# A change to a kernel

A Trainium2 kernel in Tile for eight cores. Each change is traced through the code before it is run; then its result is given, and at the end why.

## The inputs

From the reference program:

~~~python
D_MODEL = 1024
BATCH = 1
SEQ = 1024
DEPTH = 1
CHUNK = 64
N_META = 16
D_MIX = D_MODEL
D_LRU = D_MIX // 2
D_ATT = D_MIX - D_LRU
N_ATT_HEADS = 4
ATT_VDIM = D_ATT // N_ATT_HEADS
ATT_QKDIM = ATT_VDIM // 2
D_QK = N_ATT_HEADS * 2 * ATT_QKDIM
ROT_DIM = ATT_QKDIM // 4
ROPE_THETA = 500000.0
N_LRU_BLOCKS = 8
LRU_BLOCK = D_LRU // N_LRU_BLOCKS
CONV_W = 4
LRU_C = 8.0
Q_BLOCK = 128
EPS = 1e-6
SUBLN_EPS = 1e-5
D_IN = 2 * D_QK + D_ATT + D_ATT + D_LRU + D_LRU
kernel_name = "hybrid_diffattn_rglru_meta_chunk_causal"
_first_inputs = setup_float32
_narrow_inputs = setup_float32
~~~

## The kernel

This version passes the check below.

~~~python
import numpy as np
import concourse.bass as bass
import concourse.tile as tile
from concourse import mybir
from concourse.libnrt import PhysicalAddress, get_dma_mask_from_physical, logical_to_physical_core_id
AF = mybir.ActivationFunctionType
OP = mybir.AluOpType
AX = mybir.AxisListType
BF = mybir.dt.bfloat16
F32 = mybir.dt.float32
EIGHT = ("core_a", "core_b", "hbm")
LAM_INIT = 0.2
EPS = 1e-6
SUBLN_EPS = 1e-5
T = 1040
H = 528
BIG = -1.0e30
def input_shard_spec():
    return {
        "x": (None, EIGHT, None),
        "conv_w": (None, None, EIGHT),
        "conv_b": (None, EIGHT),
        "w_rgate": (None, EIGHT, None, None),
        "b_rgate": (None, EIGHT),
        "w_igate": (None, EIGHT, None, None),
        "b_igate": (None, EIGHT),
        "lru_L": (None, EIGHT),
    }
def _bf16(a):
    import ml_dtypes
    return np.ascontiguousarray(np.asarray(a, np.float32).astype(ml_dtypes.bfloat16))
def _consts():
    c = np.zeros((128, 256), np.float32)
    c[:, 0:128] = np.eye(128)
    for b in (0, 64):
        for i in range(8):
            c[b + i + 8, 128 + b + i] = -1.0
            c[b + i, 128 + b + i + 8] = 1.0
    return c
def _mask_rows():
    m = np.zeros((32, T + 1024), np.float32)
    m[0, 0:T] = 1.0
    for j in range(8):
        m[1 + j, 16 + 128 * j + 64:16 + 128 * j + 128] = BIG
        m[1 + j, T + 128 * j:T + 128 * j + 64] = 1.0
    return m
def _rope_rows():
    pos = np.arange(T, dtype=np.float32)
    inv = np.power(np.float32(500000.0), -np.arange(0, 16, 2, dtype=np.float32) / np.float32(16))
    ang = pos[:, None] * inv[None, :].astype(np.float32)
    cos, sin = np.cos(ang).T, np.sin(ang).T
    return np.stack([np.concatenate([cos, cos]), np.concatenate([sin, sin])], axis=1)
def kernel(tc, ins, outs):
    nc = tc.nc
    groups = [list(range(8))]
    pid = nc.partition_id()
    head = pid // 2
    par = pid % 2
    cst = nc.inline_tensor(_bf16(_consts()), name="cst_tab")
    mask_d = nc.inline_tensor(_bf16(_mask_rows()), name="mask_tab")
    rope_d = nc.inline_tensor(_bf16(_rope_rows()), name="rope_tab")
    fac_d = nc.inline_tensor(np.array([[1.0, 0.0], [0.0, 1.0]], np.float32), name="fac_tab")
    x, out = ins["x"], outs[0]
    w_in, w_out = ins["w_in"], ins["w_out"]
    PE, ACT, DVE, POOL = mybir.EngineType.PE, mybir.EngineType.Activation, mybir.EngineType.DVE, mybir.EngineType.Pool
    with tc.sbuf_pool(name="sb", bufs=1) as sb, \
         tc.psum_pool(name="ps", bufs=1) as ps, \
         nc.allow_non_contiguous_dma(reason="small vectors"):
        order = tc.manual_schedule(engines={PE, ACT, DVE, POOL})
        order.__enter__()
        def S(shape, dt, name, bufs=None):
            if bufs is None:
                return sb.tile(shape, dt, name=name)
            return sb.tile(shape, dt, name=name, tag=name, bufs=bufs)
        def big(shape=(128, 1024), dt=F32):
            return ps.tile(list(shape), dt, name="big", tag="big", bufs=2)
        def gen(shape, dt=F32):
            return ps.tile(list(shape), dt, name="gen", tag="gen", bufs=4)
        x_nat = S([128, 1024], BF, "x_nat")
        nc.sync.dma_start(out=x_nat[:, 0:256], in_=x[0, :, 0:256])
        nw8 = S([8, 128], BF, "nw8")
        nc.sync.dma_start(out=nw8[:], in_=ins["norm_w"][0, :].rearrange("(k p) -> k p", p=128))
        nc.sync.dma_start(out=x_nat[:, 256:1024], in_=x[0, :, 256:1024])
        cc = S([128, 256], BF, "cc")
        ident, perm = cc[:, 0:128], cc[:, 128:256]
        ones = S([128, 128], BF, "ones")
        nc.gpsimd.memset(ones[:], 1.0)
        nc.gpsimd.affine_select(out=ident, in_=ones[:], pattern=[[1, 128]], compare_op=OP.is_equal, fill=0.0, base=0, channel_multiplier=-1)
        nc.scalar.preload_act_table_set("natural_log_exp_and_others")
        w3 = w_in[0, :, :].rearrange("(k p) c -> p k c", p=128)
        wl = S([128, 8, 128], BF, "wl")
        wqk = S([128, 8, 128], BF, "wqk")
        for ks_ in (slice(0, 4), slice(4, 8)):
            for b, (w, c) in enumerate(((wl, 2048), (wl, 2560), (wqk, 0), (wqk, 512))):
                e = nc.scalar if w is wl and ks_.start == 0 else nc.sync
                e.dma_start(out=w[:, ks_, 64 * (b % 2):64 * (b % 2) + 64], in_=w3[:, ks_, bass.ds(pid * 64 + c, 64)])
        xm = S([16, 1024], BF, "xm")
        nc.gpsimd.dma_start(out=xm[:], in_=ins["meta_tokens"][:, :])
        nwb = S([16, 1024], BF, "nwb")
        nc.gpsimd.dma_start(out=nwb[:], in_=ins["norm_w"][0:1, :].to_broadcast([16, 1024]))
        va = S([128, 8, 130], BF, "va")
        vo = S([128, 4, 2, 130], BF, "vo")
        nc.gpsimd.memset(vo[:, :, :, 128:130], 1.0)
        vm = S([128, 130], BF, "vm")
        nc.gpsimd.memset(vm[:], 0.0)
        nc.gpsimd.memset(vm[0:16, 128:129], 1.0)
        kmT = S([128, 128], BF, "kmT")
        nc.gpsimd.memset(kmT[:], 0.0)
        lxb = S([128, 3 + T], BF, "lxb")
        nc.gpsimd.memset(lxb[:, 0:3], 0.0)
        sr = S([12, 2, 64], BF, "sr")
        wri = S([128, 128], BF, "wri")
        rt = S([128, 2, T], BF, "rt")
        kqT = S([128, T + 1024], BF, "kqT")
        kT, qT = kqT[:, 0:T], kqT[:, T:T + 1024]
        fab = S([128, 2], F32, "fab")
        sw = S([128, 128], BF, "sw")
        wz = S([128, 512], BF, "wz")
        nc.vector.memset(wz[:], 1.0)
        wu = big()
        def warm(n):
            for j in range(n):
                nc.tensor.matmul(wu[:, 0:512], wz[:, 0:128], wz[:], start=True, stop=True)
        warm(4)
        nc.vector.memset(rt[:, 0, :], 1.0)
        nc.vector.memset(rt[:, 1, :], 0.0)
        eps_t = S([128, 3], F32, "eps_t")
        nc.vector.memset(eps_t[:, 0:1], EPS)
        nc.vector.memset(eps_t[:, 1:2], SUBLN_EPS)
        nc.vector.memset(eps_t[:, 2:3], 1e-36)
        nmz = S([128, 8, 128], BF, "nmz")
        junk = S([128, 1024], BF, "junk")
        junk2 = S([128, 512], BF, "junk2")
        pieces = ((0, 1), (1, 2), (3, 3), (6, 2))
        where = {k0 + j: (n, j) for n, (k0, kn) in enumerate(pieces) for j in range(kn)}
        uT = [S([128, kn, 128], BF, f"uT{i}") for i, (k0, kn) in enumerate(pieces)]
        ev = [S([128, 8, kn, 128], BF, f"ev{i}") for i, (k0, kn) in enumerate(pieces)]
        pn = gen([128, 8], BF)
        nc.tensor.transpose(pn[:], nw8[:], cc[0:8, 0:8])
        nwT = S([128, 8], F32, "nwT")
        nc.vector.tensor_copy(out=nwT[:], in_=pn[:])
        for i, (k0, kn) in enumerate(pieces):
            tp = gen([128, 3, 128], BF)
            for j in range(kn):
                k = k0 + j
                nc.tensor.transpose(tp[:, j, :], x_nat[:, 128 * k:128 * k + 128], ident)
            if i == 0:
                warm(1)
            for j in range(kn):
                k = k0 + j
                if k % 2 == 0:
                    nc.vector.tensor_scalar(out=uT[i][:, j, :], in0=tp[:, j, :], scalar1=nwT[:, k:k + 1], scalar2=None, op0=OP.mult)
                else:
                    nc.scalar.activation(out=uT[i][:, j, :], in_=tp[:, j, :], func=AF.Copy, scale=nwT[:, k:k + 1])
        st = S([128, 4], F32, "st")
        nc.scalar.activation(out=junk[:, 0:512], in_=x_nat[:, 0:512], func=AF.Square, accum_out=st[:, 0:1])
        nc.vector.tensor_tensor_reduce(out=junk2[:], in0=x_nat[:, 512:1024], in1=x_nat[:, 512:1024], scale=1.0, scalar=1024.0 * EPS,
                                       op0=OP.mult, op1=OP.add, accum_out=st[:, 1:2])
        nc.vector.tensor_tensor(out=st[:, 2:3], in0=st[:, 0:1], in1=st[:, 1:2], op=OP.add)
        nc.scalar.activation(out=st[:, 3:4], in_=st[:, 2:3], func=AF.Ln, scale=1.0 / 1024)
        nc.scalar.activation(out=st[:, 3:4], in_=st[:, 3:4], func=AF.Exp, scale=-0.5)
        rs = st[:, 3:4]
        rh = S([128, 2], BF, "rh")
        nc.vector.tensor_copy(out=rh[:, 0:1], in_=rs)
        nc.vector.tensor_tensor(out=rh[:, 1:2], in0=rs, in1=rh[:, 0:1], op=OP.subtract)
        rs5 = S([128, 1], F32, "rs5")
        nc.vector.tensor_scalar(out=rs5[:], in0=rs, scalar1=0.5, scalar2=None, op0=OP.mult)
        warm(3)
        rr = S([2, 128], BF, "rr")
        ra_rs = S([2, 8, 128], BF, "ra_rs")
        on64 = S([64, 128], F32, "on64")
        nc.vector.memset(on64[:], 1.0)
        on2 = S([2, 128], BF, "on2")
        nc.vector.memset(on2[:], 1.0)
        NP = len(pieces)
        pl = big()
        pk = big()
        def proj(k):
            n, j = where[k]
            for w, p in ((wl, pl), (wqk, pk)) if k < 7 else ((wqk, pk), (wl, pl)):
                for hf in range(2):
                    nc.tensor.matmul(p[:, 512 * hf:512 * hf + 512], w[:, k, :], ev[n][:, 4 * hf:4 * hf + 4, j, :], start=(k == 0), stop=(k == 7))
        def st_rr():
            ptr = gen([2, 128], BF)
            nc.tensor.transpose(ptr[:], rh[:], ident)
            nc.vector.tensor_copy(out=rr[:], in_=ptr[:])
        with tc.collective(replica_groups=groups, shared_outs=[e[:] for e in ev] + [ra_rs[:]], sems=NP + 1) as cl:
            for i in range(NP):
                inc = cl.remote_dma_broadcast_einops(ev[i][:], uT[i][:], remote_sem=cl.sems[i], repeat="R p k t -> S p R k t")
            nc.gpsimd.dma_start(out=sr[0:4, :, :], in_=ins["conv_w"][0, :, :].unsqueeze(1).to_broadcast([4, 2, 64]))
            for i, n in enumerate(("conv_b", "b_rgate", "b_igate", "lru_L", "lambda_q1", "lambda_q2", "lambda_k1", "lambda_k2")):
                nc.gpsimd.dma_start(out=sr[4 + i:5 + i, :, :], in_=ins[n][0:1, :].unsqueeze(1).to_broadcast([1, 2, 64]))
            for i in range(NP):
                cl.wait_inc(cl.sems[i], inc, acquire=[ev[i][:]])
                if i == 0:
                    proj(0)
                    st_rr()
                    incr = cl.remote_dma_broadcast_einops(ra_rs[:], rr[:], remote_sem=cl.sems[NP], repeat="R p t -> S p R t")
            cl.wait_inc(cl.sems[NP], incr, acquire=[ra_rs[:]])
        nc.sync.dma_start(out=perm, in_=cst[:, 128:256])
        nc.sync.dma_start(out=rt[0:16, :, :], in_=rope_d[:, :, :])
        nc.sync.dma_start(out=rt[64:80, :, :], in_=rope_d[:, :, :])
        nc.sync.dma_start(out=kqT[64:96, :], in_=mask_d[:, :])
        for i, n in enumerate(("w_rgate", "w_igate")):
            nc.sync.dma_start(out=wri[:, 64 * i:64 * i + 64], in_=ins[n][0, :, :, :].to_broadcast([2, 64, 64]))
        nc.vector.memset(kqT[96:128, :], 0.0)
        nc.gpsimd.memset(nmz[:], 0.0)
        wg = S([128, 8, 512], BF, "wg")
        wo = S([128, 8, 1024], BF, "wo")
        fw = S([128, 1024], BF, "fw")
        def st_meta():
            tpm = gen([128, 8, 16], BF)
            for k in range(8):
                nc.tensor.transpose(tpm[:, k, :], um[:, 128 * k:128 * k + 128], cc[0:16, 0:16])
            umT = S([128, 8, 16], BF, "umT")
            nc.vector.tensor_copy(out=umT[:], in_=tpm[:])
            return umT
        sm0 = S([16, 2], F32, "sm0")
        nc.scalar.activation(out=junk[0:16, :], in_=xm[:], func=AF.Square, accum_out=sm0[:, 0:1])
        nc.scalar.activation(out=sm0[:, 1:2], in_=sm0[:, 0:1], func=AF.Ln, scale=1.0 / 1024, bias=eps_t[0:16, 0:1])
        nc.scalar.activation(out=sm0[:, 1:2], in_=sm0[:, 1:2], func=AF.Exp, scale=-0.5)
        um = S([16, 1024], BF, "um")
        nc.vector.scalar_tensor_tensor(out=um[:], in0=xm[:], scalar=sm0[:, 1:2], in1=nwb[:], op0=OP.mult, op1=OP.mult)
        wv = S([128, 8, 512], BF, "wv")
        for k in (0, 4):
            nc.sync.dma_start(out=wv[:, k:k + 4, :], in_=w3[:, k:k + 4, 1024:1536])
        nc.sync.dma_start(out=fab[:], in_=fac_d[bass.ds(par, 1), :].to_broadcast([128, 2]))
        nc.sync.dma_start(out=sw[:], in_=ins["subln_w"][0:1, :].to_broadcast([128, 128]))
        for k in range(1, 4):
            proj(k)
        umT = st_meta()
        proj(4)
        proj(5)
        def proj_m(w):
            pt = gen([128, 16])
            for k in range(8):
                nc.tensor.matmul(pt[:], w[:, k, :], umT[:, k, :], start=(k == 0), stop=(k == 7))
            return pt
        pm = proj_m(wl)
        nc.vector.tensor_copy(out=lxb[0:64, 3:19], in_=pm[0:64, :])
        kq0 = S([128, T], BF, "kq0")
        pm = proj_m(wqk)
        nc.vector.tensor_copy(out=kq0[:, 0:16], in_=pm[:])
        rx = [gen([128, 512]) for hf in range(2)]
        for hf in range(2):
            nc.tensor.matmul(rx[hf][:], on2[:], ra_rs[:, 4 * hf:4 * hf + 4, :], start=True, stop=True)
        rxs = S([128, 1024], F32, "rxs")
        for hf in range(2):
            nc.scalar.activation(out=rxs[:, 512 * hf:512 * hf + 512], in_=rx[hf][:], func=AF.Copy)
        proj(6)
        psr = gen([128, 12])
        nc.tensor.matmul(psr[:], sr[:].rearrange("p a c -> p (a c)"), cc[0:12, 0:12], start=True, stop=True)
        svf = S([128, 12], F32, "svf")
        nc.vector.tensor_copy(out=svf[:], in_=psr[:])
        dg = S([64, 4, 64], BF, "dg")
        def st_dg(j):
            nc.gpsimd.tensor_scalar(out=dg[:, j, :], in0=cc[0:64, 0:64], scalar1=svf[0:64, j:j + 1], scalar2=None, op0=OP.mult)
        hb = S([128, 2], F32, "hb")
        nc.vector.tensor_scalar(out=hb[:], in0=svf[:, 5:7], scalar1=0.5, scalar2=None, op0=OP.mult)
        L = svf[:, 7:8]
        spt = S([128, 8], F32, "spt")
        nc.vector.scalar_tensor_tensor(out=spt[:, 0:1], in0=L, scalar=-1.0, in1=L, op0=OP.mult, op1=OP.min)
        nc.vector.tensor_scalar(out=spt[:, 5:6], in0=L, scalar1=-1.0, scalar2=0.0, op0=OP.mult, op1=OP.max)
        st_dg(0)
        st_dg(1)
        nc.scalar.activation(out=spt[:, 1:2], in_=spt[:, 0:1], func=AF.Exp)
        nc.gpsimd.tensor_scalar(out=spt[:, 2:3], in0=spt[:, 1:2], scalar1=1.0, scalar2=None, op0=OP.add)
        st_dg(2)
        st_dg(3)
        nc.scalar.activation(out=spt[:, 3:4], in_=spt[:, 2:3], func=AF.Ln)
        lpr = S([64, 2], F32, "lpr")
        nc.vector.tensor_tensor(out=lpr[:], in0=svf[0:64, 8:10], in1=svf[0:64, 10:12], op=OP.mult)
        proj(7)
        pls = gen([128, 2])
        nc.tensor.matmul(pls[:], on64[:], lpr[:], start=True, stop=True)
        ls = S([128, 4], F32, "ls")
        nc.scalar.activation(out=ls[:, 0:2], in_=pls[:], func=AF.Exp)
        def evac(dst, o, src, hf):
            nc.vector.tensor_tensor(out=dst[:, o + 512 * hf:o + 512 * hf + 512], in0=src[:, 512 * hf:512 * hf + 512], in1=rxs[:, 512 * hf:512 * hf + 512], op=OP.mult)
        evac(kq0, 16, pk, 0)
        lraw = S([128, 1024], F32, "lraw")
        for hf in range(2):
            hs = slice(512 * hf, 512 * hf + 512)
            nc.scalar.activation(out=lraw[:, hs], in_=pl[:, hs], func=AF.Copy)
            nc.gpsimd.tensor_tensor(out=lxb[:, 19 + 512 * hf:531 + 512 * hf], in0=lraw[:, hs], in1=rxs[:, hs], op=OP.mult)
        nc.scalar.preload_act_table_set("exp_and_others")
        pv = gen([128, 4, 128])
        def st_v(ks_):
            for k in ks_:
                n, j = where[k]
                nc.tensor.matmul(pv[:].rearrange("p a b -> p (a b)"), uT[n][:, j, :], wv[:, k, :], start=(k == 0), stop=(k == 7))
            if k == 7:
                for c in range(2):
                    nc.scalar.activation(out=vo[:, :, c, 0:128], in_=pv[:], func=AF.Copy, scale=rs)
        st_v((0,))
        prm = gen([128, 16])
        nc.tensor.matmul(prm[:], perm, kq0[:, 0:16], start=True, stop=True)
        prp = gen([128, 512])
        nc.tensor.matmul(prp[:], perm, kq0[:, 16:528], start=True, stop=True)
        st_v(range(1, 8))
        pvm = gen([16, 128])
        for k in range(8):
            nc.tensor.matmul(pvm[:], umT[:, k, :], wv[:, k, bass.ds(head * 128, 128)], start=(k == 0), stop=(k == 7))
        kc = S([128, T], BF, "kc")
        ks = S([128, T], BF, "ks")
        def rope_meta():
            nc.vector.tensor_tensor(out=ks[:, 0:16], in0=prm[:], in1=rt[:, 1, 0:16], op=OP.mult)
        def rope(hf):
            lo, hi, xlo = 528 * hf, 528 + 512 * hf, 16 + 512 * hf
            if hf == 0:
                rope_meta()
                pr = prp
            else:
                pr = gen([128, 512])
                nc.tensor.matmul(pr[:], perm, kq0[:, xlo:hi], start=True, stop=True)
            nc.vector.tensor_tensor(out=kc[:, lo:hi], in0=kq0[:, lo:hi], in1=rt[:, 0, lo:hi], op=OP.mult)
            nc.vector.tensor_tensor(out=ks[:, xlo:hi], in0=pr[:], in1=rt[:, 1, xlo:hi], op=OP.mult)
            nc.vector.tensor_tensor(out=kT[0:64, lo:hi], in0=kc[64:128, lo:hi], in1=ks[64:128, lo:hi], op=OP.add)
            nc.vector.tensor_tensor(out=qT[0:64, 512 * hf:512 * hf + 512], in0=kc[0:64, xlo:hi], in1=ks[0:64, xlo:hi], op=OP.add)
        rope(0)
        evac(kq0, 16, pk, 1)
        nc.vector.tensor_copy(out=vm[0:16, 0:128], in_=pvm[:])
        nc.gpsimd.tensor_copy(out=kmT[:, 0:16], in_=kT[:, 0:16])
        with tc.collective(replica_groups=groups, shared_outs=[va[:]], sems=1) as cl:
            inc = cl.remote_dma_broadcast_einops(va[:], vo[:].rearrange("p a b c -> p (a b) c"), remote_sem=cl.sems[0], rearrange="R p S c -> S p R c")
            nc.gpsimd.tensor_copy(out=wg[0:1, 0, 0:1], in_=vo[0:1, 0, 0, 0:1])
            nc.sync.dma_start(out=wg[:], in_=w3[:, :, 1536:2048])
            nc.gpsimd.tensor_copy(out=wo[:, 0, 0:1], in_=vo[:, 0, 0, 0:1])
            nc.gpsimd.tensor_copy(out=wo[:, 4, 0:1], in_=vo[:, 0, 0, 0:1])
            nc.gpsimd.tensor_copy(out=fw[0:1, 0:1], in_=vo[0:1, 0, 0, 0:1])
            wol = w_out[0, 512:1024, :].rearrange("(r s c) f -> r c s f", r=8, s=4)
            for r in range(8):
                nc.sync.dma_start(out=wo[16 * r:16 * r + 16, 4:8, :], in_=wol[r])
            nc.sync.dma_start(out=wo[:, 0:4, :], in_=w_out[0, 0:512, :].rearrange("(h p) f -> p h f", p=128))
            nc.sync.dma_start(out=fw[:], in_=ins["final_norm_w"][:].rearrange("(o f) -> o f", o=1).to_broadcast([128, 1024]))
            nc.gpsimd.tensor_scalar(out=spt[:, 4:5], in0=spt[:, 2:3], scalar1=-1.0, scalar2=None, op0=OP.add)
            nc.gpsimd.tensor_tensor(out=spt[:, 4:5], in0=spt[:, 1:2], in1=spt[:, 4:5], op=OP.subtract)
            nc.gpsimd.tensor_tensor(out=spt[:, 3:4], in0=spt[:, 3:4], in1=spt[:, 4:5], op=OP.add)
            nc.gpsimd.tensor_tensor(out=spt[:, 3:4], in0=spt[:, 3:4], in1=spt[:, 5:6], op=OP.add)
            sp4 = S([128, 2], F32, "sp4")
            nc.gpsimd.tensor_scalar(out=sp4[:, 0:1], in0=spt[:, 3:4], scalar1=4.0, scalar2=None, op0=OP.mult)
            nc.gpsimd.tensor_scalar(out=sp4[:, 1:2], in0=spt[:, 3:4], scalar1=-4.0, scalar2=None, op0=OP.mult)
            nc.gpsimd.tensor_scalar(out=ls[:, 2:3], in0=ls[:, 1:2], scalar1=ls[:, 0:1], scalar2=-LAM_INIT, op0=OP.subtract, op1=OP.add)
            fac = S([128, 1], F32, "fac")
            nc.gpsimd.tensor_scalar(out=fac[:], in0=ls[:, 2:3], scalar1=fab[:, 1:2], scalar2=fab[:, 0:1], op0=OP.mult, op1=OP.add)
            swf = S([128, 128], F32, "swf")
            nc.gpsimd.tensor_scalar(out=swf[:], in0=sw[:], scalar1=0.5 * (1.0 - LAM_INIT), scalar2=rs, op0=OP.mult, op1=OP.mult)
            cl.wait_inc(cl.sems[0], inc, acquire=[va[:]])
        order.__exit__(None, None, None)
        order = tc.manual_schedule(engines={ACT, POOL})
        order.__enter__()
        ra = S([128, 8, 128], BF, "ra")
        rl = S([128, 4, 128], BF, "rl")
        exchange = tc.collective(replica_groups=groups, shared_outs=[ra[:], rl[:]], sems=2)
        cl = exchange.__enter__()
        sgl = S([128, 1024], F32, "sgl")
        W = H // 2
        xc = S([128, 2, W], BF, "xc")
        def st_sgl():
            nc.scalar.activation(out=sgl[64:128, :], in_=lxb[64:128, 19:19 + 1024], func=AF.Tanh, scale=0.5)
        def st_conv(c):
            pc = gen([128, W])
            for b in range(2):
                o = 512 * b + W * c
                for j in range(4):
                    nc.tensor.matmul(pc[64 * b:64 * b + 64, :], dg[:, j, :], lxb[0:64, o + j:o + j + W], start=(j == 0), stop=(j == 3))
            nc.scalar.activation(out=xc[:, c, :], in_=pc[:], func=AF.Identity, bias=svf[:, 4:5])
        sg2 = S([128, 512], F32, "sg2")
        def st_sg2(b):
            if b == 0:
                nc.gpsimd.tensor_scalar(out=sgl[64:128, :], in0=sgl[64:128, :], scalar1=1.0, scalar2=None, op0=OP.add)
            nc.gpsimd.tensor_tensor(out=sg2[64 * b:64 * b + 64, :], in0=sgl[64:128, 512 * b:512 * b + 512], in1=lxb[64:128, 19 + 512 * b:531 + 512 * b], op=OP.mult)
        tg = S([128, 512], F32, "tg")
        G = S([128, 4, 128], F32, "G")
        gate_psum = []
        def st_gate_mm():
            pgt = gen([128, 512])
            gate_psum.append(pgt)
            for k in range(8):
                n, j = where[k]
                nc.tensor.matmul(pgt[:], uT[n][:, j, :], wg[:, k, :], start=(k == 0), stop=(k == 7))
        def st_gate_act():
            pgt = gate_psum[0]
            nc.scalar.activation(out=tg[:], in_=pgt[:], func=AF.Tanh, scale=rs5[:])
        def st_gate_dve():
            pgt = gate_psum[0]
            nc.vector.scalar_tensor_tensor(out=G[:].rearrange("p a b -> p (a b)"), in0=tg[:], scalar=1.0, in1=pgt[:], op0=OP.add, op1=OP.mult)
            nc.gpsimd.tensor_tensor(out=G[:], in0=G[:], in1=swf[:].unsqueeze(1).to_broadcast([128, 4, 128]), op=OP.mult)
        SC = 0.125
        mxm = S([128, 8], F32, "mxm")
        oo = S([128, 8, 128], BF, "oo")
        probs = {}
        def meta_max(hf):
            smm = gen([128, 4, 16])
            for i in range(4):
                q0 = 512 * hf + 128 * i
                nc.tensor.matmul(smm[:, i, :], qT[:, q0:q0 + 128], kT[:, 0:16], start=True, stop=True)
            nc.vector.tensor_reduce(out=mxm[:, 4 * hf:4 * hf + 4], in_=smm[:], axis=AX.X, op=OP.max, negate=True)
        def st_scores(i):
            qs = slice(128 * i, 128 * i + 128)
            nk = 128 * (i + 1)
            mx = S([128, 2], F32, "mx", 3)
            for n, a in enumerate(range(0, nk, 512)):
                b = min(a + 512, nk)
                p = gen([128, 512])
                nc.tensor.matmul(p[:, 0:b - a], qT[:, qs], kT[:, 16 + a:16 + b], start=True, stop=True)
                nc.vector.tensor_reduce(out=mx[:, n:n + 1], in_=p[:, 0:b - a], axis=AX.X, op=OP.max, negate=True)
            if nk <= 512:
                nc.vector.tensor_tensor(out=nmz[:, i, 64:65], in0=mx[:, 0:1], in1=mxm[:, i:i + 1], op=OP.min)
            else:
                nc.vector.scalar_tensor_tensor(out=nmz[:, i, 64:65], in0=mx[:, 0:1], scalar=mx[:, 1:2], in1=mxm[:, i:i + 1], op0=OP.min, op1=OP.min)
        def st_row(i):
            pr = gen([128, 128])
            nc.tensor.matmul(pr[:], nmz[:, i, :], ident, start=True, stop=True)
            nc.scalar.activation(out=qT[64:65, 128 * i:128 * i + 128], in_=pr[64:65, :], func=AF.Copy)
        def st_probs(i):
            qs = slice(128 * i, 128 * i + 128)
            P = S([128, 9, 128], BF, "P", 3)
            p = gen([128, 4, 128]) if i < 3 else big((128, 8, 128))
            for j in range(i + 1):
                nc.tensor.matmul(p[:, j, :], kT[:, 16 + 128 * j:144 + 128 * j], qT[:, qs], start=True, stop=True)
            if i < 7:
                nc.tensor.matmul(p[:, i + 1, :], kmT[:], qT[:, qs], start=True, stop=True)
                nc.scalar.activation(out=P[:, 0:i + 2, :], in_=p[:, 0:i + 2, :], func=AF.Exp, scale=SC)
            else:
                pe = gen([128, 128])
                nc.tensor.matmul(pe[:], kmT[:], qT[:, qs], start=True, stop=True)
                nc.scalar.activation(out=P[:, 0:8, :], in_=p[:], func=AF.Exp, scale=SC)
                nc.scalar.activation(out=P[:, 8, :], in_=pe[:], func=AF.Exp, scale=SC)
            probs[i] = P
        def st_av(i):
            P = probs[i]
            o = gen([128, 132])
            for j in range(i + 1):
                nc.tensor.matmul(o[:, 0:129], P[:, j, :], va[:, j, 0:129], start=(j == 0), stop=False)
            nc.tensor.matmul(o[:, 0:129], P[:, i + 1, :], vm[:, 0:129], start=False, stop=True)
            rc = S([128, 1], F32, "rc", 2)
            nc.vector.reciprocal(out=rc[:], in_=o[:, 128:129])
            nc.vector.tensor_scalar(out=oo[:, i, :], in0=o[:, 0:128], scalar1=rc[:], scalar2=fac[:], op0=OP.mult, op1=OP.mult)
        th = S([128, H], F32, "th")
        aa = S([128, H], F32, "aa")
        tr = []
        def st_gates(g):
            if True:
                t_ = S([128, H], F32, f"tri{g}")
                for c in range(2):
                    pg = gen([128, W])
                    for b in (0, 64):
                        nc.tensor.matmul(pg[b:b + 64, :], wri[b:b + 64, 64 * g:64 * g + 64], xc[b:b + 64, c, :], start=True, stop=True)
                    nc.scalar.activation(out=t_[:, W * c:W * c + W], in_=pg[:], func=AF.Tanh, scale=0.5, bias=hb[:, g:g + 1])
                tr.append(t_)
        ix = S([128, H], F32, "ix")
        a2 = S([128, H], F32, "a2")
        m2 = S([128, H], F32, "m2")
        mu = S([128, H], F32, "mu")
        bb = S([128, H], F32, "bb")
        def st_th():
            nc.scalar.activation(out=th[:], in_=tr[0][:], func=AF.Tanh, scale=sp4[:, 0:1], bias=sp4[:, 0:1])
            nc.scalar.activation(out=aa[:], in_=tr[0][:], func=AF.Exp, scale=sp4[:, 1:2], bias=sp4[:, 1:2])
            nc.gpsimd.tensor_scalar(out=ix[:], in0=tr[1][:], scalar1=1.0, scalar2=0.25, op0=OP.add, op1=OP.mult)
            nc.gpsimd.tensor_tensor(out=ix[:], in0=ix[:], in1=xc[:].rearrange("p c w -> p (c w)"), op=OP.mult)
            nc.gpsimd.tensor_tensor(out=a2[:], in0=aa[:], in1=aa[:], op=OP.mult)
            nc.vector.scalar_tensor_tensor(out=m2[:], in0=a2[:], scalar=1.0, in1=th[:], op0=OP.add, op1=OP.mult)
            nc.vector.memset(m2[0:64, 0:1], 1.0)
        def st_mu():
            nc.scalar.preload_act_table_set("natural_log_exp_and_others")
            nc.scalar.activation(out=mu[:], in_=m2[:], func=AF.Ln, bias=eps_t[:, 2:3])
            nc.scalar.activation(out=mu[:], in_=mu[:], func=AF.Exp, scale=0.5)
            nc.gpsimd.tensor_tensor(out=bb[:], in0=mu[:], in1=ix[:], op=OP.mult)
        hh = S([128, H], F32, "hh")
        h0 = S([128, 1], F32, "h0")
        yg = S([64, 1024], BF, "yg")
        def st_scan(b):
            if b == 0:
                nc.vector.tensor_tensor_scan(out=hh[0:64, :], data0=aa[0:64, :], data1=bb[0:64, :], initial=0.0, op0=OP.mult, op1=OP.add)
                nc.vector.tensor_copy(out=h0[64:128, :], in_=hh[0:64, H - 1:H])
            else:
                nc.vector.tensor_tensor_scan(out=hh[64:128, 16:H], data0=aa[64:128, 16:H], data1=bb[64:128, 16:H], initial=h0[64:128, :], op0=OP.mult, op1=OP.add)
            bs = slice(64 * b, 64 * b + 64)
            nc.gpsimd.tensor_tensor(out=yg[:, 512 * b:512 * b + 512], in0=hh[bs, 16:H], in1=sg2[bs, :], op=OP.mult)
        meta_max(0)
        st_scores(0)
        st_scores(1)
        st_row(0)
        st_conv(0)
        st_conv(1)
        st_scores(2)
        st_row(1)
        st_probs(0)
        rope(1)
        st_gates(0)
        st_gates(1)
        st_scores(3)
        st_row(2)
        st_probs(1)
        st_th()
        st_row(3)
        st_probs(2)
        meta_max(1)
        st_scores(4)
        st_sgl()
        st_gate_mm()
        st_gate_act()
        st_sg2(0)
        st_sg2(1)
        st_scores(5)
        st_row(4)
        st_probs(3)
        st_av(0)
        st_mu()
        st_scores(6)
        st_row(5)
        st_probs(4)
        st_av(1)
        st_scores(7)
        st_row(6)
        st_probs(5)
        st_av(2)
        st_gate_dve()
        st_av(3)
        st_row(7)
        st_probs(6)
        st_scan(0)
        st_av(4)
        st_probs(7)
        st_scan(1)
        st_av(5)
        st_av(6)
        st_av(7)
        inc1 = cl.remote_dma_broadcast_einops(rl[:], yg[:], remote_sem=cl.sems[1], rearrange="R (s c) (S t) -> S (R c) s t", sizes={"s": 4, "t": 128})
        inc0 = cl.remote_dma_broadcast_einops(ra[:], oo[:], remote_sem=cl.sems[0], rearrange="R p S c -> S p R c")
        cl.wait_inc(cl.sems[1], inc1, acquire=[rl[:]])
        cl.wait_inc(cl.sems[0], inc0, acquire=[ra[:]])
        exchange.__exit__(None, None, None)
        order.__exit__(None, None, None)
        parts = ((0, 512), (512, 768), (768, 1024))
        po = [gen([128, c1 - c0]) for c0, c1 in parts]
        for n, (c0, c1) in enumerate(parts):
            nc.tensor.matmul(po[n][:], ident, x_nat[:, c0:c1], start=True, stop=False)
            for i in range(4):
                nc.tensor.matmul(po[n][:], rl[:, i, :], wo[:, 4 + i, c0:c1], start=False, stop=False)
        dd = S([128, 4, 128], F32, "dd")
        fs = S([128, 12], F32, "fs")
        for h2 in range(2):
            nc.vector.tensor_tensor(out=dd[:, 2 * h2:2 * h2 + 2, :], in0=ra[:, 4 * h2:4 * h2 + 4:2, :], in1=ra[:, 4 * h2 + 1:4 * h2 + 4:2, :], op=OP.add)
        for h in range(4):
            if h < 2:
                nc.scalar.activation(out=junk[:, 0:128], in_=dd[:, h, :], func=AF.Square, accum_out=fs[:, h:h + 1])
            else:
                nc.vector.tensor_tensor_reduce(out=junk2[:, 0:128], in0=dd[:, h, :], in1=dd[:, h, :], scale=1.0, scalar=0.0,
                                               op0=OP.mult, op1=OP.add, accum_out=fs[:, h:h + 1])
        nc.vector.tensor_tensor(out=dd[:], in0=dd[:], in1=G[:], op=OP.mult)
        nc.scalar.activation(out=fs[:, 4:8], in_=fs[:, 0:4], func=AF.Ln, scale=1.0 / 128, bias=eps_t[:, 1:2])
        nc.scalar.activation(out=fs[:, 4:8], in_=fs[:, 4:8], func=AF.Exp, scale=-0.5)
        on = S([128, 4, 128], BF, "on")
        aT = S([128, 4, 128], BF, "aT")
        pa = big((128, 4, 128), BF)
        for h2 in range(2):
            for h in (2 * h2, 2 * h2 + 1):
                if h % 2 == 0:
                    nc.vector.tensor_scalar(out=on[:, h, :], in0=dd[:, h, :], scalar1=fs[:, 4 + h:5 + h], scalar2=None, op0=OP.mult)
                else:
                    nc.scalar.activation(out=on[:, h, :], in_=dd[:, h, :], func=AF.Copy, scale=fs[:, 4 + h:5 + h])
                nc.tensor.transpose(pa[:, h, :], on[:, h, :], ident)
            if h2 == 0:
                nc.vector.tensor_copy(out=aT[:, 0:2, :], in_=pa[:, 0:2, :])
            else:
                nc.scalar.activation(out=aT[:, 2:4, :], in_=pa[:, 2:4, :], func=AF.Copy)
        ex = S([128, 1024], F32, "ex")
        for n, (c0, c1) in enumerate(parts):
            for h in range(4):
                nc.tensor.matmul(po[n][:], aT[:, h, :], wo[:, h, c0:c1], start=False, stop=(h == 3))
            nc.scalar.activation(out=junk[:, c0:c1], in_=po[n][:], func=AF.Square, accum_out=fs[:, 8 + n:9 + n])
            if n == 2:
                nc.vector.tensor_reduce(out=fs[:, 11:12], in_=fs[:, 8:11], axis=AX.X, op=OP.add)
            nc.vector.tensor_tensor(out=ex[:, c0:c1], in0=po[n][:], in1=fw[:, c0:c1], op=OP.mult)
        nc.scalar.activation(out=fs[:, 11:12], in_=fs[:, 11:12], func=AF.Ln, scale=1.0 / 1024, bias=eps_t[:, 0:1])
        nc.scalar.activation(out=fs[:, 11:12], in_=fs[:, 11:12], func=AF.Exp, scale=-0.5)
        NF = 4
        FW = 1024 // NF
        fin = [S([128, FW], BF, f"fin{i}") for i in range(NF)]
        allo = [S([128, 8, FW], BF, f"allo{i}") for i in range(NF)]
        for i in range(NF):
            cs = slice(FW * i, FW * i + FW)
            nc.vector.tensor_scalar(out=fin[i][:], in0=ex[:, cs], scalar1=fs[:, 11:12], scalar2=None, op0=OP.mult)
        ov = out[0, :, :].rearrange("(r p) f -> p r f", p=128)
        with tc.collective(replica_groups=groups, shared_outs=[a[:] for a in allo], sems=NF) as cl:
            for arm in tc.SwitchCoreId([mybir.EngineType.Pool, mybir.EngineType.SP], n=256):
                rank = arm.logical % 8
                phys = [logical_to_physical_core_id(arm.logical - rank + r, arm.node_id_4) for r in range(8)]
                to = PhysicalAddress.from_phys(phys[0], node_id=arm.node_id_4)
                masks = [get_dma_mask_from_physical(p, phys[0]) for p in phys]
                arrivals = sum(m.bit_count() for m in masks)
                for i in range(NF):
                    cl.remote_dma(allo[i][:, rank, :], fin[i][:], remote_sem=cl.sems[i], pid=to.pnc, routing_id=to.rid, dma_engine_mask=masks[rank])
                if rank == 0:
                    for i in range(NF):
                        cl.wait_inc(cl.sems[i], arrivals, acquire=[allo[i][:]])
                        nc.sync.dma_start(out=ov[:, :, FW * i:FW * i + FW], in_=allo[i][:])
~~~

## The check

Each version is built for the chip and then run in the instruction-level simulator with its race detector on. The run must end, and the outputs must be finite and agree with the reference within bounds. A version can fail by a data race, a semaphore race, a deadlock, NaN or inf, wrong values, a read of memory that it has not written, or a refusal by the build. The simulator fills memory that was never written with NaN and refuses most reads of bytes that still belong to an earlier tile. Tile gives a tile its slot at its first write; tiles of one tag take their slots in the order in which the code first writes them, while other ready work may be reordered; a deadlock over slots is found when the kernel is built. The race detector takes semaphore waits and drains, with what follows from them, as order. Queue order serves between TensorE's matmuls and transposes, except in the row-tile case below; on another engine it does not order a compute instruction's write after an earlier compute instruction's read, whatever the distance. It also counts as data races, when nothing orders them, two engines on one PSUM bank and 32-partition quadrant, reads included; two matmuls from different row tiles of one tiling mode into one bank and quadrant; and two Pool instructions in which different Q7 cores both read or both write the same 16 partitions, the cores being counted from each operand's start partition. A wait on an engine's compute instruction covers its earlier compute instructions. Most reads of SBUF or PSUM bytes last written under another tensor's name are refused, padding included.

## Change 1, to the kernel above

~~~diff
--- before.py
+++ after.py
@@ -108,7 +108,8 @@
         nc.gpsimd.memset(kmT[:], 0.0)
         lxb = S([128, 3 + T], BF, "lxb")
         nc.gpsimd.memset(lxb[:, 0:3], 0.0)
-        sr = S([12, 2, 64], BF, "sr")
+        sr = S([8, 2, 64], BF, "sr")
+        lr4 = S([4, 64], BF, "lr4")
         wri = S([128, 128], BF, "wri")
         rt = S([128, 2, T], BF, "rt")
         kqT = S([128, T + 1024], BF, "kqT")
@@ -188,7 +189,7 @@
             for i in range(NP):
                 inc = cl.remote_dma_broadcast_einops(ev[i][:], uT[i][:], remote_sem=cl.sems[i], repeat="R p k t -> S p R k t")
             nc.gpsimd.dma_start(out=sr[0:4, :, :], in_=ins["conv_w"][0, :, :].unsqueeze(1).to_broadcast([4, 2, 64]))
-            for i, n in enumerate(("conv_b", "b_rgate", "b_igate", "lru_L", "lambda_q1", "lambda_q2", "lambda_k1", "lambda_k2")):
+            for i, n in enumerate(("conv_b", "b_rgate", "b_igate", "lru_L")):
                 nc.gpsimd.dma_start(out=sr[4 + i:5 + i, :, :], in_=ins[n][0:1, :].unsqueeze(1).to_broadcast([1, 2, 64]))
             for i in range(NP):
                 cl.wait_inc(cl.sems[i], inc, acquire=[ev[i][:]])
@@ -224,6 +225,8 @@
         wv = S([128, 8, 512], BF, "wv")
         for k in (0, 4):
             nc.sync.dma_start(out=wv[:, k:k + 4, :], in_=w3[:, k:k + 4, 1024:1536])
+        for i, n in enumerate(("lambda_q1", "lambda_q2", "lambda_k1", "lambda_k2")):
+            nc.sync.dma_start(out=lr4[i:i + 1, :], in_=ins[n][0:1, :])
         nc.sync.dma_start(out=fab[:], in_=fac_d[bass.ds(par, 1), :].to_broadcast([128, 2]))
         nc.sync.dma_start(out=sw[:], in_=ins["subln_w"][0:1, :].to_broadcast([128, 128]))
         for k in range(1, 4):
@@ -248,9 +251,9 @@
         for hf in range(2):
             nc.scalar.activation(out=rxs[:, 512 * hf:512 * hf + 512], in_=rx[hf][:], func=AF.Copy)
         proj(6)
-        psr = gen([128, 12])
-        nc.tensor.matmul(psr[:], sr[:].rearrange("p a c -> p (a c)"), cc[0:12, 0:12], start=True, stop=True)
-        svf = S([128, 12], F32, "svf")
+        psr = gen([128, 8])
+        nc.tensor.matmul(psr[:], sr[:].rearrange("p a c -> p (a c)"), cc[0:8, 0:8], start=True, stop=True)
+        svf = S([128, 8], F32, "svf")
         nc.vector.tensor_copy(out=svf[:], in_=psr[:])
         dg = S([64, 4, 64], BF, "dg")
         def st_dg(j):
@@ -268,13 +271,7 @@
         st_dg(2)
         st_dg(3)
         nc.scalar.activation(out=spt[:, 3:4], in_=spt[:, 2:3], func=AF.Ln)
-        lpr = S([64, 2], F32, "lpr")
-        nc.vector.tensor_tensor(out=lpr[:], in0=svf[0:64, 8:10], in1=svf[0:64, 10:12], op=OP.mult)
         proj(7)
-        pls = gen([128, 2])
-        nc.tensor.matmul(pls[:], on64[:], lpr[:], start=True, stop=True)
-        ls = S([128, 4], F32, "ls")
-        nc.scalar.activation(out=ls[:, 0:2], in_=pls[:], func=AF.Exp)
         def evac(dst, o, src, hf):
             nc.vector.tensor_tensor(out=dst[:, o + 512 * hf:o + 512 * hf + 512], in0=src[:, 512 * hf:512 * hf + 512], in1=rxs[:, 512 * hf:512 * hf + 512], op=OP.mult)
         evac(kq0, 16, pk, 0)
@@ -289,9 +286,8 @@
             for k in ks_:
                 n, j = where[k]
                 nc.tensor.matmul(pv[:].rearrange("p a b -> p (a b)"), uT[n][:, j, :], wv[:, k, :], start=(k == 0), stop=(k == 7))
-            if k == 7:
-                for c in range(2):
-                    nc.scalar.activation(out=vo[:, :, c, 0:128], in_=pv[:], func=AF.Copy, scale=rs)
+        def st_vo(c):
+            nc.scalar.activation(out=vo[:, :, c, 0:128], in_=pv[:], func=AF.Copy, scale=rs)
         st_v((0,))
         prm = gen([128, 16])
         nc.tensor.matmul(prm[:], perm, kq0[:, 0:16], start=True, stop=True)
@@ -317,43 +313,11 @@
             nc.vector.tensor_tensor(out=ks[:, xlo:hi], in0=pr[:], in1=rt[:, 1, xlo:hi], op=OP.mult)
             nc.vector.tensor_tensor(out=kT[0:64, lo:hi], in0=kc[64:128, lo:hi], in1=ks[64:128, lo:hi], op=OP.add)
             nc.vector.tensor_tensor(out=qT[0:64, 512 * hf:512 * hf + 512], in0=kc[0:64, xlo:hi], in1=ks[0:64, xlo:hi], op=OP.add)
+        def st_kq():
+            evac(kq0, 16, pk, 1)
         rope(0)
-        evac(kq0, 16, pk, 1)
-        nc.vector.tensor_copy(out=vm[0:16, 0:128], in_=pvm[:])
         nc.gpsimd.tensor_copy(out=kmT[:, 0:16], in_=kT[:, 0:16])
-        with tc.collective(replica_groups=groups, shared_outs=[va[:]], sems=1) as cl:
-            inc = cl.remote_dma_broadcast_einops(va[:], vo[:].rearrange("p a b c -> p (a b) c"), remote_sem=cl.sems[0], rearrange="R p S c -> S p R c")
-            nc.gpsimd.tensor_copy(out=wg[0:1, 0, 0:1], in_=vo[0:1, 0, 0, 0:1])
-            nc.sync.dma_start(out=wg[:], in_=w3[:, :, 1536:2048])
-            nc.gpsimd.tensor_copy(out=wo[:, 0, 0:1], in_=vo[:, 0, 0, 0:1])
-            nc.gpsimd.tensor_copy(out=wo[:, 4, 0:1], in_=vo[:, 0, 0, 0:1])
-            nc.gpsimd.tensor_copy(out=fw[0:1, 0:1], in_=vo[0:1, 0, 0, 0:1])
-            wol = w_out[0, 512:1024, :].rearrange("(r s c) f -> r c s f", r=8, s=4)
-            for r in range(8):
-                nc.sync.dma_start(out=wo[16 * r:16 * r + 16, 4:8, :], in_=wol[r])
-            nc.sync.dma_start(out=wo[:, 0:4, :], in_=w_out[0, 0:512, :].rearrange("(h p) f -> p h f", p=128))
-            nc.sync.dma_start(out=fw[:], in_=ins["final_norm_w"][:].rearrange("(o f) -> o f", o=1).to_broadcast([128, 1024]))
-            nc.gpsimd.tensor_scalar(out=spt[:, 4:5], in0=spt[:, 2:3], scalar1=-1.0, scalar2=None, op0=OP.add)
-            nc.gpsimd.tensor_tensor(out=spt[:, 4:5], in0=spt[:, 1:2], in1=spt[:, 4:5], op=OP.subtract)
-            nc.gpsimd.tensor_tensor(out=spt[:, 3:4], in0=spt[:, 3:4], in1=spt[:, 4:5], op=OP.add)
-            nc.gpsimd.tensor_tensor(out=spt[:, 3:4], in0=spt[:, 3:4], in1=spt[:, 5:6], op=OP.add)
-            sp4 = S([128, 2], F32, "sp4")
-            nc.gpsimd.tensor_scalar(out=sp4[:, 0:1], in0=spt[:, 3:4], scalar1=4.0, scalar2=None, op0=OP.mult)
-            nc.gpsimd.tensor_scalar(out=sp4[:, 1:2], in0=spt[:, 3:4], scalar1=-4.0, scalar2=None, op0=OP.mult)
-            nc.gpsimd.tensor_scalar(out=ls[:, 2:3], in0=ls[:, 1:2], scalar1=ls[:, 0:1], scalar2=-LAM_INIT, op0=OP.subtract, op1=OP.add)
-            fac = S([128, 1], F32, "fac")
-            nc.gpsimd.tensor_scalar(out=fac[:], in0=ls[:, 2:3], scalar1=fab[:, 1:2], scalar2=fab[:, 0:1], op0=OP.mult, op1=OP.add)
-            swf = S([128, 128], F32, "swf")
-            nc.gpsimd.tensor_scalar(out=swf[:], in0=sw[:], scalar1=0.5 * (1.0 - LAM_INIT), scalar2=rs, op0=OP.mult, op1=OP.mult)
-            cl.wait_inc(cl.sems[0], inc, acquire=[va[:]])
-        order.__exit__(None, None, None)
-        order = tc.manual_schedule(engines={ACT, POOL})
-        order.__enter__()
-        ra = S([128, 8, 128], BF, "ra")
-        rl = S([128, 4, 128], BF, "rl")
-        exchange = tc.collective(replica_groups=groups, shared_outs=[ra[:], rl[:]], sems=2)
-        cl = exchange.__enter__()
-        sgl = S([128, 1024], F32, "sgl")
+        sgl = S([128, 1024], BF, "sgl")
         W = H // 2
         xc = S([128, 2, W], BF, "xc")
         def st_sgl():
@@ -367,16 +331,30 @@
             nc.scalar.activation(out=xc[:, c, :], in_=pc[:], func=AF.Identity, bias=svf[:, 4:5])
         sg2 = S([128, 512], F32, "sg2")
         def st_sg2(b):
-            if b == 0:
-                nc.gpsimd.tensor_scalar(out=sgl[64:128, :], in0=sgl[64:128, :], scalar1=1.0, scalar2=None, op0=OP.add)
-            nc.gpsimd.tensor_tensor(out=sg2[64 * b:64 * b + 64, :], in0=sgl[64:128, 512 * b:512 * b + 512], in1=lxb[64:128, 19 + 512 * b:531 + 512 * b], op=OP.mult)
+            nc.vector.scalar_tensor_tensor(out=sg2[64 * b:64 * b + 64, :], in0=sgl[64:128, 512 * b:512 * b + 512], scalar=1.0,
+                                           in1=lxb[64:128, 19 + 512 * b:531 + 512 * b], op0=OP.add, op1=OP.mult)
+        fac = S([128, 1], F32, "fac")
+        def st_lam():
+            plr = gen([64, 4])
+            nc.tensor.matmul(plr[:], lr4[:], cc[0:4, 0:4], start=True, stop=True)
+            lrs = S([64, 4], F32, "lrs")
+            nc.vector.tensor_copy(out=lrs[:], in_=plr[:])
+            lpr = S([64, 2], F32, "lpr")
+            nc.vector.tensor_tensor(out=lpr[:], in0=lrs[:, 0:2], in1=lrs[:, 2:4], op=OP.mult)
+            pls = gen([128, 2])
+            nc.tensor.matmul(pls[:], on64[:], lpr[:], start=True, stop=True)
+            ls = S([128, 4], F32, "ls")
+            nc.scalar.activation(out=ls[:, 0:2], in_=pls[:], func=AF.Exp)
+            nc.gpsimd.tensor_scalar(out=ls[:, 2:3], in0=ls[:, 1:2], scalar1=ls[:, 0:1], scalar2=-LAM_INIT, op0=OP.subtract, op1=OP.add)
+            nc.gpsimd.tensor_scalar(out=fac[:], in0=ls[:, 2:3], scalar1=fab[:, 1:2], scalar2=fab[:, 0:1], op0=OP.mult, op1=OP.add)
         tg = S([128, 512], F32, "tg")
         G = S([128, 4, 128], F32, "G")
         gate_psum = []
-        def st_gate_mm():
-            pgt = gen([128, 512])
-            gate_psum.append(pgt)
-            for k in range(8):
+        def st_gate_mm(part):
+            if part == 0:
+                gate_psum.append(gen([128, 512]))
+            pgt = gate_psum[0]
+            for k in range(4 * part, 4 * part + 4):
                 n, j = where[k]
                 nc.tensor.matmul(pgt[:], uT[n][:, j, :], wg[:, k, :], start=(k == 0), stop=(k == 7))
         def st_gate_act():
@@ -389,7 +367,7 @@
         SC = 0.125
         mxm = S([128, 8], F32, "mxm")
         oo = S([128, 8, 128], BF, "oo")
-        probs = {}
+        probs, avs = {}, {}
         def meta_max(hf):
             smm = gen([128, 4, 16])
             for i in range(4):
@@ -434,6 +412,9 @@
             for j in range(i + 1):
                 nc.tensor.matmul(o[:, 0:129], P[:, j, :], va[:, j, 0:129], start=(j == 0), stop=False)
             nc.tensor.matmul(o[:, 0:129], P[:, i + 1, :], vm[:, 0:129], start=False, stop=True)
+            avs[i] = o
+        def st_norm(i):
+            o = avs[i]
             rc = S([128, 1], F32, "rc", 2)
             nc.vector.reciprocal(out=rc[:], in_=o[:, 128:129])
             nc.vector.tensor_scalar(out=oo[:, i, :], in0=o[:, 0:128], scalar1=rc[:], scalar2=fac[:], op0=OP.mult, op1=OP.mult)
@@ -460,6 +441,7 @@
             nc.gpsimd.tensor_scalar(out=ix[:], in0=tr[1][:], scalar1=1.0, scalar2=0.25, op0=OP.add, op1=OP.mult)
             nc.gpsimd.tensor_tensor(out=ix[:], in0=ix[:], in1=xc[:].rearrange("p c w -> p (c w)"), op=OP.mult)
             nc.gpsimd.tensor_tensor(out=a2[:], in0=aa[:], in1=aa[:], op=OP.mult)
+        def st_m2():
             nc.vector.scalar_tensor_tensor(out=m2[:], in0=a2[:], scalar=1.0, in1=th[:], op0=OP.add, op1=OP.mult)
             nc.vector.memset(m2[0:64, 0:1], 1.0)
         def st_mu():
@@ -481,52 +463,93 @@
         meta_max(0)
         st_scores(0)
         st_scores(1)
+        st_vo(0)
         st_row(0)
+        st_vo(1)
+        with tc.collective(replica_groups=groups, shared_outs=[va[:]], sems=1) as cl:
+            inc = cl.remote_dma_broadcast_einops(va[:], vo[:].rearrange("p a b c -> p (a b) c"), remote_sem=cl.sems[0], rearrange="R p S c -> S p R c")
+            nc.gpsimd.tensor_copy(out=wg[0:1, 0, 0:1], in_=vo[0:1, 0, 0, 0:1])
+            nc.sync.dma_start(out=wg[:], in_=w3[:, :, 1536:2048])
+            nc.gpsimd.tensor_copy(out=wo[:, 0, 0:1], in_=vo[:, 0, 0, 0:1])
+            nc.gpsimd.tensor_copy(out=wo[:, 4, 0:1], in_=vo[:, 0, 0, 0:1])
+            nc.gpsimd.tensor_copy(out=fw[0:1, 0:1], in_=vo[0:1, 0, 0, 0:1])
+            wol = w_out[0, 512:1024, :].rearrange("(r s c) f -> r c s f", r=8, s=4)
+            for r in range(8):
+                nc.sync.dma_start(out=wo[16 * r:16 * r + 16, 4:8, :], in_=wol[r])
+            nc.sync.dma_start(out=wo[:, 0:4, :], in_=w_out[0, 0:512, :].rearrange("(h p) f -> p h f", p=128))
+            nc.sync.dma_start(out=fw[:], in_=ins["final_norm_w"][:].rearrange("(o f) -> o f", o=1).to_broadcast([128, 1024]))
+            nc.gpsimd.tensor_scalar(out=spt[:, 4:5], in0=spt[:, 2:3], scalar1=-1.0, scalar2=None, op0=OP.add)
+            nc.gpsimd.tensor_tensor(out=spt[:, 4:5], in0=spt[:, 1:2], in1=spt[:, 4:5], op=OP.subtract)
+            nc.gpsimd.tensor_tensor(out=spt[:, 3:4], in0=spt[:, 3:4], in1=spt[:, 4:5], op=OP.add)
+            nc.gpsimd.tensor_tensor(out=spt[:, 3:4], in0=spt[:, 3:4], in1=spt[:, 5:6], op=OP.add)
+            sp4 = S([128, 2], F32, "sp4")
+            nc.gpsimd.tensor_scalar(out=sp4[:, 0:1], in0=spt[:, 3:4], scalar1=4.0, scalar2=None, op0=OP.mult)
+            nc.gpsimd.tensor_scalar(out=sp4[:, 1:2], in0=spt[:, 3:4], scalar1=-4.0, scalar2=None, op0=OP.mult)
+            swf = S([128, 128], F32, "swf")
+            nc.gpsimd.tensor_scalar(out=swf[:], in0=sw[:], scalar1=0.5 * (1.0 - LAM_INIT), scalar2=rs, op0=OP.mult, op1=OP.mult)
+            cl.wait_inc(cl.sems[0], inc, acquire=[va[:]])
+        ra = S([128, 8, 128], BF, "ra")
+        rl = S([128, 4, 128], BF, "rl")
+        exchange = tc.collective(replica_groups=groups, shared_outs=[ra[:], rl[:]], sems=2)
+        cl = exchange.__enter__()
+        st_kq()
+        st_scores(2)
         st_conv(0)
-        st_conv(1)
-        st_scores(2)
         st_row(1)
         st_probs(0)
+        st_conv(1)
         rope(1)
+        nc.vector.tensor_copy(out=vm[0:16, 0:128], in_=pvm[:])
         st_gates(0)
-        st_gates(1)
-        st_scores(3)
         st_row(2)
         st_probs(1)
+        st_scores(3)
+        st_gates(1)
         st_th()
+        meta_max(1)
+        st_probs(2)
         st_row(3)
-        st_probs(2)
-        meta_max(1)
         st_scores(4)
+        st_probs(3)
         st_sgl()
-        st_gate_mm()
+        st_lam()
+        st_m2()
+        st_gate_mm(0)
+        st_row(4)
+        st_scores(5)
+        st_probs(4)
+        st_gate_mm(1)
         st_gate_act()
+        st_gate_dve()
+        st_row(5)
+        st_scores(6)
+        st_mu()
+        st_av(0)
+        st_norm(0)
+        st_probs(5)
+        st_av(1)
+        st_norm(1)
+        st_row(6)
+        st_scores(7)
+        st_av(2)
+        st_norm(2)
+        st_row(7)
+        st_av(3)
+        st_norm(3)
         st_sg2(0)
         st_sg2(1)
-        st_scores(5)
-        st_row(4)
-        st_probs(3)
-        st_av(0)
-        st_mu()
-        st_scores(6)
-        st_row(5)
-        st_probs(4)
-        st_av(1)
-        st_scores(7)
-        st_row(6)
-        st_probs(5)
-        st_av(2)
-        st_gate_dve()
-        st_av(3)
-        st_row(7)
         st_probs(6)
         st_scan(0)
         st_av(4)
+        st_norm(4)
         st_probs(7)
         st_scan(1)
         st_av(5)
+        st_norm(5)
         st_av(6)
+        st_norm(6)
         st_av(7)
+        st_norm(7)
         inc1 = cl.remote_dma_broadcast_einops(rl[:], yg[:], remote_sem=cl.sems[1], rearrange="R (s c) (S t) -> S (R c) s t", sizes={"s": 4, "t": 128})
         inc0 = cl.remote_dma_broadcast_einops(ra[:], oo[:], remote_sem=cl.sems[0], rearrange="R p S c -> S p R c")
         cl.wait_inc(cl.sems[1], inc1, acquire=[rl[:]])
~~~

### Trace

1. Hunks in diff order.
- `sr` shrinks to 8 partitions, and `lr4` [4, 64] BF is new.
- The gpsimd loop drops the four lambda vectors. They now arrive through `nc.sync` into `lr4`.
- `psr` and `svf` narrow to 8 columns. The `lpr`/`pls`/`ls` block leaves its old place.
- `st_v` loses its vo copies, and `st_vo(c)` is new.
- `evac(kq0, 16, pk, 1)` becomes `st_kq`. The `vm` copy moves after `rope(1)`. The va collective moves after `st_row(0)`.
- `order.__exit__` and the re-entry `tc.manual_schedule(engines={ACT, POOL})` disappear. `sgl` becomes BF.
- `st_sg2` is now one DVE instruction per half. `st_lam` is new (two gen tiles).
- `st_gate_mm` is split in two, `st_norm` is split from `st_av`, and `st_m2` from `st_th`.
- The call list is reordered. Tags touched: gen (4), big (2), P (3), mx (3), rc (2).

2. Small vectors. `svf` columns still used are 0-3 (`st_dg`), 4 (conv bias), 5:7 (`hb`) and 7 (`L`). All are within 8. `sr` rows 0:4 take conv_w and 4:8 the four biases, so all 8 rows are written before `psr`, and `cc[0:8, 0:8]` is the matching identity.
`lr4` rows 0..3 are written by the four DMAs. `plr` [64, 4] = lr4.T times a 4x4 identity, so columns are q1, q2, k1, k2. `lrs[:, 0:2]` times `lrs[:, 2:4]` gives q1·k1 and q2·k2, as before. The partition count of 64 agrees with `on64`.
The lambda DMAs moved from gpsimd to sync, and a cast is legal only from GpSimd. Other parameters (`norm_w`, `subln_w`, `w_rgate`) already reach BF tiles through `nc.sync`. The lambdas' own dtype is not printed, so this is not fully closed, only unlikely to matter.

3. `st_sg2` operands: `sgl[64:128, ...]` and `lxb[64:128, ...]` both start at partition 64, the same quadrant, both in SBUF, so the two-input quadrant rule is kept. (1 + tanh) times lx is the former value, with tanh rounded to bf16. `st_sgl()` precedes both calls. Closed.

4. Scheduling scope. The first `order = tc.manual_schedule(engines={PE, ACT, DVE, POOL})` was formerly closed after the va collective, and the attention part ran under {ACT, POOL} only. The diff removes that exit and the second entry. The only remaining `order.__exit__` stands after `exchange.__exit__`. Hence PE, ACT, DVE and POOL are all kept in written order through the attention part. Any slot wait must therefore be met by an instruction that comes earlier in written order on its engine, or one not blocked behind the waiter.

5. Is tag gen (4) still enough? At `pvm` the live tiles are `pv`, `prm`, `prp`, `pvm`: 4. `rope(0)` reads `prm` and `prp`, leaving 2. `meta_max(0)`, `st_scores(0)`, `st_scores(1)` and `st_row(0)` each add one and read it at once: 3 at most. `st_vo(1)` frees `pv`. From `st_scores(2)` to `rope(1)` there is `pvm` plus one. The `vm` copy then frees `pvm`. `pgt` lives from `st_gate_mm(0)` to `st_gate_dve`, with `st_row(4)` and `st_scores(5)` taking one each: 2 to 3. The `o` tile of each `st_av` is read by the very next `st_norm`. The gen tag fits.

6. Tag big (2). `pl` is last read by the `lraw` copies, and `pk` by `st_kq()`, which is written before `st_probs(3)`, the first big user in attention. The big tile of probs(3) is read by its own Exp on ACT. No shortage arises from counts alone.

7. Tag P: `P = S([128, 9, 128], BF, "P", 3)`, three slots, unchanged by the diff. First write is the Exp on ACT in `st_probs(i)`; last read is the `st_av(i)` matmuls on PE. The new list reads: probs(0), probs(1), probs(2), row(3), scores(4), probs(3), sgl, lam, m2, gate_mm(0), row(4), scores(5), probs(4), gate_mm(1), gate_act, gate_dve, row(5), scores(6), mu, av(0).
- probs(0): slot 1 of 3. probs(1): slot 2. probs(2): slot 3. No `st_av` has been written yet.
- probs(3): the Exp needs a fourth tile. The only way to a slot is the release of P0, whose last reader is `st_av(0)`.
- probs(4) would need P1, whose reader `st_av(1)` is later still.

8. Can `st_av(0)` run while the Exp of probs(3) waits? PE is in written order, so before av(0) it must issue the matmuls of `st_lam`, `st_gate_mm(0)`, row(4), scores(5), probs(4) and more.
- `st_lam`: `plr` depends on `lr4` and `cc`, the fp32 `pls` on DVE, and both can run.
- row(4): its matmul can run, but its ACT copy `nc.scalar.activation(out=qT[64:65, 128 * i:128 * i + 128], ...)` stands behind the waiting Exp on ACT.
- probs(4): `nc.tensor.matmul(p[:, j, :], ..., qT[:, qs], ...)` reads row 64 of `qT[:, 512:640]`, which that ACT copy writes. It cannot start.
- av(0) stands behind probs(4) on PE.
So Exp of probs(3) (ACT) waits for av(0) (PE), av(0) is behind probs(4) on PE, which waits for the copy of row(4) on ACT, which is behind Exp of probs(3). The cycle is closed.

9. Might the passing version have had the same shape? It wrote probs(0), probs(1), probs(2), probs(3), av(0): also four P tiles ahead of av(0). There PE was not in the manual set, so av(0) could be taken by the scheduler ahead of other PE work, and no ACT instruction stood between probs(3) and what av(0) needs; its inputs are P0, `va` and `vm`. Nothing later than the Exp fed it. Now five P tiles precede av(0) and PE is pinned. The Exp of probs(4) would in turn need the slot that av(1) releases, so the margin shrank twice.

10. Remaining places. Row 64: every `st_row(i)` follows `st_scores(i)` and precedes `st_probs(i)`, for i = 0..7; `meta_max(1)` precedes scores(4). scores(2) reads `qT` 256:384 and `kT` 16:400, both from `rope(0)`. `vm` is filled before av(0). `st_mu` follows `st_m2`, which follows `st_th`. `st_vo(0)` and `st_vo(1)` both precede the va broadcast. The marker copies from `vo` into `wg`, `wo` and `fw` follow them too. `rc` and `mx` are read at once, so their rings do not block.

11. Weighing. The value paths checked hold, save the unprinted lambda dtype. The P ring is short by at least one slot at probs(3), and the pinned PE order puts the only release behind work that depends on ACT. The fault does not depend on timing and is a slot cycle, so the build should find it before any simulation. Forecast: deadlock over the slots of tag P.

Verdict before the run: it deadlocks (chance of passing: 4 in 100).

### Result

The version deadlocked.

~~~text
concourse.bass_interp.DeadlockException: Deadlock detected!
Tile P_566 (needed by I-573, InstActivation from kernel.py::402) is waiting for a slot of tag 'P' (without tag= or offset=, a tile's tag is its name) of pool 'sb' (bufs=3); all of that tag's slots are held by P_483, P_517, P_548.
If the tiles on a line above must be live at the same time, raise bufs= for their tag or give some of them another tag.
Core 0, ins I-574, InstActivation from kernel.py::324 deadlocked waiting for instruction I-573, InstActivation from kernel.py::402 to start in instruction I-574
Core 0, ins I-584, InstActivation from kernel.py::347 deadlocked waiting for instruction I-574, InstActivation from kernel.py::324 to start in instruction I-584
Core 0, ins I-585, InstTensorScalarPtr from kernel.py::348 deadlocked waiting for instruction I-584, InstActivation from kernel.py::347 to complete in instruction I-585
Core 0, ins I-586, InstTensorScalarPtr from kernel.py::349 deadlocked waiting for instruction I-585, InstTensorScalarPtr from kernel.py::348 to complete in instruction I-586
Core 0, ins I-596, InstActivation from kernel.py::393 deadlocked waiting for instruction I-584, InstActivation from kernel.py::347 to start in instruction I-596
Core 0, ins I-607, InstMatmult from kernel.py::399 deadlocked waiting for instruction I-596, InstActivation from kernel.py::393 to complete in instruction I-607
Core 0, ins I-608, InstMatmult from kernel.py::399 deadlocked waiting for instruction I-596, InstActivation from kernel.py::393 to complete in instruction I-608
Core 0, ins I-608, InstMatmult from kernel.py::399 deadlocked waiting for instruction I-607, InstMatmult from kernel.py::399 to start in instruction I-608
Core 0, ins I-609, InstMatmult from kernel.py::399 deadlocked waiting for instruction 
~~~

## Trying a fix

Steps 7 and 8 found it: P_483, P_517 and P_548 belong to probs(0) to probs(2); P_566 is for I-573, the Exp of probs(3) at line 402. I-596 is row(4)'s copy, I-607 and I-608 matmuls of probs(4). Five tiles precede av(0), so five slots are enough.

~~~diff
--- before.py
+++ after.py
@@ -394,5 +394,5 @@
         def st_probs(i):
             qs = slice(128 * i, 128 * i + 128)
-            P = S([128, 9, 128], BF, "P", 3)
+            P = S([128, 9, 128], BF, "P", 5)
             p = gen([128, 4, 128]) if i < 3 else big((128, 8, 128))
             for j in range(i + 1):
~~~

With five slots probs(0) to probs(4) fit before av(0); probs(5), probs(6) and probs(7) reuse slots freed by av(0), av(1) and av(2), all written earlier. Two more tiles cost 4608 bytes per partition on a total near 178000, below about 208 KiB. Counts of gen, big, rc and mx fit in written order. The remaining risk is a hidden race or value error, since nothing was simulated yet. Chance of passing: 88 in 100.

The patched version passed the check.

The run confirms that five slots for P are enough, and shows no second fault behind the first; it was a run of the check, not of a chip. Which fault the sync DMAs, the split `st_norm` or the bf16 `sgl` might have had alone was not tested hunk by hunk. The patch cures the fault for the check. It keeps the whole change and the pinned order, and gives up 4608 bytes per partition.

## Why change 1 failed

The rule, from the code and the message: a slot is released by the last use of its tile (here its last reader), and an engine held in written order cannot pass a waiter, so when a tile finds its ring full, the last use of a tile in that ring must be able to run without anything that is queued behind the waiting writer. Slots for every tile first written before the first release are enough where, as here, each later tile has a release of its own written before it, but they are not always necessary: they are where that reader is blocked in this way or the tiles must be live at the same time. Before the change, row(4) preceded probs(3), `st_av(0)` followed it directly, and PE was outside the manual set, so `st_av(0)` could be taken while ACT waited.

On a chip. The build stops while the instructions are being ordered, so no program exists and nothing reaches a chip.

The trace in hindsight. Steps 7 and 8 decided it: three slots, no `st_av` before the fourth tile, and the loop through row(4) and probs(4).

Step 5 miscounts. "`st_row(4)` and `st_scores(5)` taking one each: 2 to 3": with `nk` = 768, `st_scores(5)` takes two gen tiles. Even if `pgt`, the row(4) tile and both of these are live together, that makes 4, and the tag still fits.

Step 2 left the lambda dtype open; the patched version keeps those lines, and its pass shows that the check accepts the sync DMAs. Its "the four biases" is a slip of wording: `sr` rows 4:7 take three biases and row 7 takes `lru_L`, so all 8 rows are still written.

To carry over. When a reordering moves the writers of a ring tag ahead of their readers, or adds an engine to the manual order, count the tiles first written before the first release, and check whether anything between waits on the engine that is blocked.
